# A change to a kernel

A Trainium2 kernel in raw Bass. Each change is traced through the code before it is run; then its result is given, and at the end why.

## The inputs

From the reference program:

~~~python
D_MODEL = 1024
BATCH = 1
SEQ = 1024
DEPTH = 1
HEAD_DIM = 64
D_ATTN = D_MODEL // 2
N_HEADS = D_ATTN // HEAD_DIM
DILATED_GROUPS = ((128, 1), (512, 4), (2048, 16))
N_GROUPS = len(DILATED_GROUPS)
N_QKV = 3 * N_GROUPS * N_HEADS * HEAD_DIM
D_HYENA = D_MODEL // 2
HYENA_ORDER = 2
FILTER_EMB = 33
FILTER_WIDTH = 64
DECAY_TARGET = 1e-2
FAST_DECAY_PCT = 0.3
SLOW_DECAY_PCT = 1.5
N_IN = N_QKV + D_ATTN + 3 * D_HYENA + D_HYENA + 2 * D_MODEL
DEEPNORM_ALPHA = (2 * DEPTH) ** 0.25
DEEPNORM_BETA = (8 * DEPTH) ** -0.25
LN_EPS = 1e-5
D_MIX = D_MODEL
SSM_WIDTH = D_MIX // 2
SSM_GROUP = 16
SSM_GROUPS = SSM_WIDTH // SSM_GROUP
SSM_STATE = 64
MLA_HEADS = 4
QK_NOPE = 128
QK_ROPE = 64
QK_DIM = QK_NOPE + QK_ROPE
V_HEAD = 128
MLA_WIDTH = MLA_HEADS * V_HEAD
Q_LORA = 256
KV_LORA = 128
PLE_DIM = 256
ROPE_THETA = 10000.0
Q_BLOCK = 128
RMS_EPS = 1e-6
DT_MIN = 1e-3
DT_MAX = 1e-1
MAX_POS_OFFSET = 4096
DEEPNORM_ALPHA_2 = (2 * DEPTH) ** 0.25
D_IN = sum(IN_SPLITS)
def setup_inputs(seed=0):
    out = dict(first_inputs(seed))
    for name, value in second_inputs(seed + 1).items():
        if name != "x":
            out[name + "_2"] = value
    return out
def setup_inputs(seed=0):
    import zlib
    import numpy as np
    out = dict(_drawn_inputs(seed))
    spreads = {}
    factors = {'b_ada': 4.304,
     'b_in': 5.459,
     'conv_b': 4.704,
     'filt_bias': 3.695,
     'b_out': 8.0,
     'ln_b': 5.656,
     'ln_emb_b_2': 2.901,
     'a_re_2': 64.0,
     'a_im_2': 64.0,
     'log_dt_2': 64.0,
     'b_re_2': 64.0,
     'b_im_2': 64.0,
     'c_re_2': 64.0,
     'c_im_2': 64.0,
     'w_glu_2': 7.655,
     'b_glu_2': 64.0,
     'q_norm_g_2': 8.0,
     'kv_norm_g_2': 8.0,
     'ln_b_2': 2.841}
    for name, (base, spread) in spreads.items():
        noise = np.random.default_rng([zlib.crc32(name.encode()), seed]).standard_normal(out[name].shape)
        drawn = base * np.exp(spread * noise) if base else spread * noise
        out[name] = __import__('jax').numpy.asarray(drawn.astype(out[name].dtype))
    for name, factor in factors.items():
        out[name] = (out[name] * factor).astype(out[name].dtype)
    return out
~~~

## The kernel

This version passes the check below. Parts that the changes do not touch are left out, as marked.

~~~python
import math
from contextlib import ExitStack
import numpy as np
import concourse.bass as bass
from concourse import mybir
fp32 = mybir.dt.float32
fp32r = mybir.dt.float32r
i32 = mybir.dt.int32
ALU = mybir.AluOpType
ACT = mybir.ActivationFunctionType
AX = mybir.AxisListType
P = 128
ARENA = 52400
S = 1024
D = 1024
KT = D // P
NT = S // P
HD = 64
CH = 512
N_QKV = 4608
COL_GATTN = N_QKV
COL_HY = COL_GATTN + CH
COL_R = COL_HY + 4 * CH
# ... lines 24 to 41 left out
    for name, n, k, roots, scale in (("B", 512, 256, math.pi * (2 * np.arange(256) + 1) / 512, 2 / 512 / 4),
                                     ("N", 256, 128, math.pi * (2 * np.arange(128) + 1) / 256, 2 / 256 / 8),
                                     ("C", 256, 256, 2 * math.pi * np.arange(256) / 256, 1 / 256 / 8)):
# ... lines 45 to 87 left out
        self.nc, self.io = nc, io
        self.ctx = ExitStack()
        self.A = self.ctx.enter_context(nc.sbuf_tensor("arena", [P, ARENA], fp32))
        self.base = nc.sbuf_base - ARENA * 4
        self.PS = self.ctx.enter_context(nc.psum_tensor("banks", [P, 8, 512], fp32))
        self.phase_sems = []
        self.out_done = self.ctx.enter_context(nc.semaphore("out_done"))
    def at(self, off, *dims):
        assert off + int(np.prod(dims)) <= ARENA, (off, dims)
        return self.shaped(self.A[:, off:off + int(np.prod(dims))], dims)
    def part(self, name, off, *dims):
        n = int(np.prod(dims))
        assert off + n <= ARENA, (off, n)
        t = self.nc.alloc_sbuf_tensor_at(name, [P, n], fp32r, offset=self.base + 4 * off)
        return self.shaped(t[:, :], dims)
# ... lines 103 to 118 left out
def split_product(nc, out, lhs, rhs, start, stop):
    (lh, ll), (rh, rl) = lhs, rhs
    nc.tensor.matmul(out, ll, rh, start=start, stop=False)
    nc.tensor.matmul(out, lh, rl, start=False, stop=False)
    return nc.tensor.matmul(out, lh, rh, start=False, stop=stop)
def bcast_rows(ap1d, n=P):
    return ap1d.partition_broadcast(n)
IDENT = 0
COLS1 = 128
COLS2 = COLS1 + 128
MODT = COLS2 + 64
GATE = MODT + 16
MLPC = GATE + 1024
HT = 1408
# ... lines 133 to 135 left out
N_COLS1 = 120
def reduced_sine_argument(nc, link, out, x, k, quarter=0.0):
# ... lines 138 to 149 left out
def prepare(K):
    nc, io = K.nc, K.io
# ... lines 152 to 162 left out
    ident, hT, modT, gate = K.at(IDENT, P), K.at(HT, KT, S), K.at(MODT, 16), K.at(GATE, D)
    cols1, cols2 = K.at(COLS1, N_COLS1), K.at(COLS2, 64)
    PS = K.PS
    with ExitStack() as ctx:
# ... lines 167 to 173 left out
        block = ctx.enter_context(nc.Block())
# ... lines 175 to 191 left out
        def _(pool):
            nc.gpsimd.memset(rows[:, :, :], 0.0).then_inc(zero_ready, 1)
            w = io["w_ada"][0].rearrange("(k p) n -> p k n", p=P)
            for c in range(6):
                if c >= 2:
                    pool.wait_ge(mod_done, c - 1)
                pool.dma_start(wada[:, c % 2, :, :], w[:, :, c * 512:(c + 1) * 512]).then_inc(wada_in[c % 2], 16)
        @block.scalar
        def _(act):
            act.wait_ge(var_ready, 1)
            nc.scalar.activation(std, mv[:, :, 1], ACT.Sqrt).then_inc(std_ready, 1)
            act.wait_ge(modT_ready, 1)
            for n in range(16):
                k, h = n // 2, n % 2
                act.wait_ge(tr_done, n + 1)
                nc.scalar.activation(hT[:, k, h * 512:(h + 1) * 512], PS[:, n % 4, :], ACT.Identity,
                                     bias=modT[:, k:k + 1], scale=modT[:, 8 + k:9 + k]).then_inc(hT_ready, 1)
        @block.vector
        def _(dve):
            chain = Count(order)
            def link(ins, signal=chain):
                signal.by(ins)
                dve.wait_ge(signal.sem, signal.n)
# ... lines 215 to 229 left out
            for i in range(NT):
                nc.vector.tensor_scalar(xr[:, i, :], xr[:, i, :], mv[:, i, 0:1], std[:, i:i + 1],
                                        ALU.subtract, ALU.mult).then_inc(norm_ready, 1)
# ... lines 233 to 243 left out
        def _(pe):
            pe.wait_ge(row_in, 16 * 10)
            nc.tensor.transpose(PS[:, 7, 0:128], rows[:, 0, :], ident)
            nc.tensor.transpose(PS[:, 7, 128:256], rows[:, 1, :], ident).then_inc(rows_tr, 1)
# ... lines 248 to 270 left out
LF = X1T + 4096
HS = LF + 8192
FWORK = HS + 18 * 512
GHY = FWORK + 10240
class FilterNetwork:
    def __init__(self, K):
        self.K, nc, io = K, K.nc, K.io
# ... lines 278 to 281 left out
    def load(self, pool):
        io, put = self.K.io, self.small_in
        for n, name in enumerate(("filt_b1", "filt_b2", "filt_b3", "filt_freq")):
            pool.dma_start(self.mlpc[0:HD, n:n + 1], io[name].rearrange("o (p a) -> p (o a)", a=1)).then_inc(put, 16)
        pool.dma_start(self.posT[0:33, :], io["posT"]).then_inc(put, 16)
        pool.dma_start(self.wf[0:33, 0, :], io["filt_w1"][0]).then_inc(put, 16)
        pool.dma_start(self.wf[0:HD, 1, :], io["filt_w2"][0]).then_inc(put, 16)
        pool.dma_start(self.wf[0:HD, 2, :], io["filt_w3"][0]).then_inc(put, 16)
    def pe(self, pe, layer):
        nc, PS = self.K.nc, self.K.PS
# ... lines 292 to 304 left out
        nc, PS = self.K.nc, self.K.PS
# ... lines 306 to 315 left out
    def act(self, act, layer):
        act.wait_ge(self.arg, layer + 1)
        dst = self.h3 if layer == 2 else self.hA
        self.K.nc.scalar.activation(dst[0:HD, :], self.hA[0:HD, :], ACT.Sin).then_inc(self.sin, 1)
class HyenaProjections:
    def __init__(self, K, name, first, x2=None, ghy=None):
        self.K, self.x2, self.ghy = K, x2, ghy
        self.tiles = list(range(first, first + 8))
        self.wt, self.pb, self.ub = K.at(HS, 4, KT, P), K.at(HS + 4096, 2, S + 2), K.at(HS + 4096 + 2 * (S + 2), 2, S)
        self.hT, self.cols1, self.ident = K.at(HT, KT, S), K.at(COLS1, N_COLS1), K.at(IDENT, P)
        self.rows_of = [K.at(ZV, 8, CH), K.at(X1T, 8, CH)]
        s = lambda n: K.sem(name + n)
        self.w_in = [s(f"w_in{b}") for b in range(4)]
        self.proj_done, self.p_ready, self.conv_done, self.tr_done, self.z_ready, self.border_ready = (
            s(n) for n in ("proj", "p_ready", "conv", "tr", "z", "border"))
    def load(self, sp, conv):
        w = self.K.io["w_in"][0].rearrange("(k p) n -> p k n", p=P)
        for n, t in enumerate(self.tiles):
            if n >= 4:
                sp.wait_ge(self.proj_done, n - 3)
            c0 = COL_HY + t * P
            sp.dma_start(self.wt[:, n % 4, :, :], w[:, :, c0:c0 + P]).then_inc(self.w_in[n % 4], 16)
            if n >= 3:
                for t in {3: range(0, 4), 4: range(4, 6), 5: range(6, 10), 6: range(10, 16)}.get(n, ()):
                    conv.load_decay(sp, t)
    def project(self, pe, n):
        nc, PS = self.K.nc, self.K.PS
        pe.wait_ge(self.w_in[n % 4], 16 * (n // 4 + 1))
# ... lines 344 to 351 left out
        nc, PS = self.K.nc, self.K.PS
# ... lines 353 to 360 left out
    def take_projection(self, act, n):
        nc, PS, t = self.K.nc, self.K.PS, self.tiles[n]
# ... lines 363 to 365 left out
        bias = self.cols1[:, COL_HY // P + t:COL_HY // P + t + 1]
# ... lines 367 to 373 left out
    def take_rows(self, act, n):
        nc, PS = self.K.nc, self.K.PS
# ... lines 376 to 378 left out
        dst = self.rows_of[self.tiles[n] // 4][:, :, (self.tiles[n] % 4) * P:(self.tiles[n] % 4 + 1) * P]
# ... lines 380 to 398 left out
LEAVES = {"P": (4, 0, 2), "M": (4, 4, 2), "B": (4, 8, 2), "N": (2, 12, 1), "C": (2, 14, 2)}
# ... lines 400 to 403 left out
def spectrum_pair(H, name, q):
    kt, first, pairs = LEAVES[name]
    return H[:, first + q, :], H[:, first + pairs + q, :]
class LongConvolution:
    def __init__(self, K, order_no):
        self.K, self.order_no, io = K, order_no, K.io
# ... lines 410 to 419 left out
        self.w_in, self.dec_in, self.mat_in = s("w_in"), [s(f"dec_in{b}") for b in range(4)], [s("mat_in0"), s("mat_in1")]
# ... lines 421 to 424 left out
    def matrix(self, n):
        rows, cols = self.K.io[self.matrices[n]].shape
        return self.mat[:, n % 2, 0:rows // P * cols].rearrange("p (k c) -> p k c", c=cols)
    def used_after(self, stage, name):
        kt, first, pairs = LEAVES[name]
# ... lines 430 to 433 left out
    def load_filter(self, sp):
        io = self.K.io
        for d in range(2):
            c0 = self.order_no * 1024 + d * CH
            sp.dma_start(self.w4[0:HD, d, :], io["filt_w4"][0, :, c0:c0 + CH]).then_inc(self.w_in, 16)
        sp.dma_start(self.bias_row[0:1, :], io["filt_bias"][0, self.order_no:self.order_no + 1, :]).then_inc(self.w_in, 16)
# ... lines 440 to 448 left out
    def filter_rows(self, pe, t0, t1):
        if t0 == 0:
            pe.wait_ge(self.w_in, 48)
# ... lines 452 to 456 left out
    def forward(self, pe, n, name, neg_in, cyc_in, mm_sem, bank_free):
        kt, first, pairs = LEAVES[name]
        ins, m = leaf_inputs(name, [neg_in[:, i, :] for i in range(8)], [cyc_in[:, i, :] for i in range(8)]), self.matrix(n)
# ... lines 460 to 484 left out
    def inverse(self, pe):
        nc, PS, H, job = self.K.nc, self.K.PS, self.H, 0
        for n, name in enumerate(NAMES):
            kt, first, pairs = LEAVES[name]
# ... lines 489 to 505 left out
    def take_filter_spectra(self, act):
        t = 0
        for name in NAMES:
            for q in range(LEAVES[name][2]):
                for dst in spectrum_pair(self.H, name, q):
                    act.wait_ge(self.hs_mm, t + 1)
                    self.K.nc.scalar.copy(dst, self.K.PS[:, t % 8, :]).then_inc(self.hs_ready, 1)
                    t += 1
    def take_inverse(self, act):
        nc, PS, job = self.K.nc, self.K.PS, 0
        for name in NAMES:
            out_tiles = self.K.io["inv_" + name].shape[1] // P
            act.wait_ge(self.zs_ready, 9)
            for i in range(out_tiles if self.order_no == 0 else 4):
                act.wait_ge(self.iv_mm, job + 1)
                if self.order_no == 0:
                    nc.scalar.copy(self.rec_of[name][:, i, :], PS[:, job % 8, :]).then_inc(self.iv_ready, 1)
                else:
                    dst = self.rec_of[name][:, :, i * P:(i + 1) * P]
                    nc.scalar.copy(dst, PS[:, job % 8, 0:out_tiles * P].rearrange("p (a b) -> p a b", b=P)).then_inc(self.iv_ready, 1)
# ... lines 526 to 533 left out
        for lo, hi in ((0, 2), (4, 6)):
            link(nc.vector.scalar_tensor_tensor(v[:, hi:hi + 2, :], v[:, hi:hi + 2, :], -R2, v[:, lo:lo + 2, :], ALU.mult, ALU.add))
            link(nc.vector.scalar_tensor_tensor(v[:, lo:lo + 2, :], v[:, lo:lo + 2, :], 2.0, v[:, hi:hi + 2, :], ALU.mult, ALU.subtract))
    def decay_rows(self, dve, t0, t1):
        for t in range(t0, t1):
            dve.wait_ge(self.f_mm, t + 1)
            dve.wait_ge(self.dec_in[t % 4], 16 * (t // 4 + 1))
            dst = (self.neg if t < 8 else self.cyc)[:, t % 8, :]
            self.K.nc.vector.tensor_tensor(dst, self.K.PS[:, 4 + t % 2, :], self.dec[:, t % 4, :], ALU.mult).then_inc(self.f_ready, 1)
# ... lines 543 to 558 left out
    def multiply_spectra(self, dve, link):
        nc, PS, H, tmp, pair = self.K.nc, self.K.PS, self.H, self.tmp, 0
        dve.wait_ge(self.hs_ready, 18)
        for name in NAMES:
            kt, first, pairs = LEAVES[name]
            for q in range(pairs):
# ... lines 565 to 571 left out
                hr, hi = spectrum_pair(H, name, q)
# ... lines 573 to 577 left out
                nc.vector.tensor_tensor(hi, tmp[:, 2, :], tmp[:, 3, :], ALU.add).then_inc(self.zs_ready, 1)
    def recombine(self, dve, link):
# ... lines 580 to 584 left out
        link(nc.vector.scalar_tensor_tensor(Am[:, 2:4, :], Am[:, 2:4, :], 2.0, Am[:, 0:2, :], ALU.mult, ALU.subtract))
# ... lines 586 to 590 left out
def hyena(K):
    nc = K.nc
    x2, ghy, yT = K.at(X1T, 4, S), K.at(GHY, 4, S), K.at(X1T, 4, S)
    with ExitStack() as ctx:
# ... lines 595 to 599 left out
        block = ctx.enter_context(nc.Block())
        @block.sync
        def _(sp):
            for o in range(2):
                if o == 1:
                    sp.wait_ge(lc[0].zs_mm, 18)
                lc[o].load_filter(sp)
                if o == 1:
                    sp.wait_ge(lc[0].iv_mm, lc[0].jobs)
                hy[o].load(sp, lc[o])
        @block.gpsimd
        def _(pool):
            net.load(pool)
            lc[0].load_matrices(pool)
            pool.wait_ge(lc[0].iv_mm, lc[0].jobs)
            lc[1].load_matrices(pool)
# ... lines 616 to 639 left out
        def _(act):
            for o in range(2):
                act.wait_ge(hy[o].border_ready, 1)
                for n in range(8):
                    hy[o].take_projection(act, n)
                    if n >= 2:
                        hy[o].take_rows(act, n - 2)
                    if o == 0 and n < 3:
                        net.act(act, n)
                hy[o].take_rows(act, 6)
                hy[o].take_rows(act, 7)
                lc[o].take_filter_spectra(act)
                lc[o].take_inverse(act)
        @block.vector
        def _(dve):
            chain = Count(order)
            def link(ins, signal=chain):
                signal.by(ins)
                dve.wait_ge(signal.sem, signal.n)
# ... lines 659 to 678 left out
            lc[1].recombine(dve, link)
            for c in range(4):
                yc = lc[1].z[:, :, c * P:(c + 1) * P]
# ... lines 682 to 687 stand in the diff
UNITS = 32
def unit_kind(u):
    return u < 16, (u % 16) // 2, u % 2
def first_key(i):
    return min(max(P * i - 64, 0), S - 256)
V_TILES = ([(0, 0, 1), (0, 128, 1)] + [(0, 64 + P * m, 1) for m in range(7)] + [(0, 768, 1), (0, 896, 1)]
           + [(1, c + 512 * half, 4) for c in range(4) for half in range(2)] + [(2, r, 8) for r in range(8)])
V_GROUPS = [list(range(g, min(g + 4, len(V_TILES)))) for g in range(0, len(V_TILES), 4)]
def unit_blocks(u):
    strided, i, _ = unit_kind(u)
    if strided:
        return [V_TILES.index((1, i % 4, 4)), V_TILES.index((1, i % 4 + 512, 4)), V_TILES.index((2, i, 8))]
# ... lines 700 to 716 stand in the diff
    st_a = K.at(o, 8, 2, 66); o += 1056
    nm = K.at(o, 4); o += 4
    mx = K.at(o, 16); o += 16
# ... lines 720 to 726 stand in the diff
    halves = 2 * TILES
    def tile_column(T):
        j, t = T // TILES, T % TILES
        return (36 + j) if t == 9 else (t // 3) * 12 + (t % 3) * 4 + j
    def dest(T):
        j, t = T // TILES, T % TILES
        return gat[:, j % 2, :] if t == 9 else (vT[:, t - 6, :] if t >= 6 else qk[:, j % 2, t, :])
    def projections(j):
        after = [[] for _ in range(UNITS + 1)]
        if j + 1 < pairs:
            for n in range(halves):
                after[min(2 * n, UNITS) if n < 16 else UNITS].append((j + 1) * halves + n)
        return after
    def bank_of_t(j, n):
        g = j * 41 + n
# ... lines 742 to 747 stand in the diff
        s_done, s_taken, nm_ready, exp_done, pv_done, o_ready = s("s_done"), s("s_taken"), s("nm"), s("exp"), s("pv"), s("o")
        sums_out, sums_in, comb_d, comb_e, comb_done, y_ready = s("sums_out"), s("sums_in"), s("comb_d"), s("comb_e"), s("comb"), s("y")
# ... lines 750 to 782 stand in the diff
                if g >= 2:
                    pe.wait_ge(t_taken, g - 1)
                for i, src in enumerate(sources):
                    last = nc.tensor.transpose(PS[:, b, i * P:(i + 1) * P], src, ident)
                last.then_inc(t_done, 1)
            def scores(j, u):
                U = UNITS * j + u
                strided, i, h = unit_kind(u)
                if U >= 2:
                    pe.wait_ge(s_taken, U - 1)
                head = slice(64 * h, 64 * h + 64)
                q = lambda g: qk[head, j % 2, g, :]
                k = lambda g: qk[head, j % 2, 3 + g, :]
                b = PS[:, U % 2, :]
# ... lines 797 to 800 left out
                    k0 = first_key(i)
                    last = nc.tensor.matmul(b[:, 0:256], q(0)[:, i * P:(i + 1) * P], k(0)[:, k0:k0 + 256], start=True, stop=True)
                last.then_inc(s_done, 1)
# ... lines 804 to 810 stand in the diff
                pe.wait_ge(t_taken, bank_of_t(j, 7 + u)[0] + 1)
                if U >= 2:
                    pe.wait_ge(o_ready, U - 1)
                blocks = unit_blocks(u)
                for b, v in enumerate(blocks):
                    last = nc.tensor.matmul(PS[:, 4 + U % 2, 0:HD], pt[:, U % 2, b * P:(b + 1) * P], vrows[:, v, h * HD:(h + 1) * HD],
# ... lines 817 to 820 left out
            for j in range(pairs):
# ... lines 822 to 835 left out
                    project(n)
                pe.wait_ge(comb_done, j + 1)
                for g in range(2):
# ... lines 839 to 850 stand in the diff
            def stats_of(u):
                strided, i, h = unit_kind(u)
                return (st_b if strided else st_a)[:, i, h, :]
            def exponentials(j, u):
# ... lines 855 to 866 stand in the diff
                if j >= 1:
                    act.wait_ge(sums_out, 16 * j)
                    act.wait_ge(comb_done, j)
# ... lines 870 to 878 left out
                nc.scalar.activation(ex, ex, ACT.Exp, scale=0.125).then_inc(comb_e, 1)
# ... lines 880 to 882 left out
        def _(dve):
# ... lines 884 to 886 left out
            def link(ins, signal=chain):
                signal.by(ins)
                dve.wait_ge(signal.sem, signal.n)
            def take_scores(j, u):
                U = UNITS * j + u
                strided, i, h = unit_kind(u)
                n = 384 if strided else 256
                col = 768 + 384 * (i // 4) if strided else 256 * (0 if i == 0 else 2 if i == NT - 1 else 1)
                st = (st_b if strided else st_a)[:, i, h, :]
# ... lines 896 to 902 stand in the diff
            def take_transposes(j, n, dst, wait=None):
                g, b = bank_of_t(j, n)
                dve.wait_ge(t_done, g + 1)
                cols = dst.shape[1] * (dst.shape[2] if len(dst.shape) == 3 else 1)
                src = PS[:, b, 0:cols]
# ... lines 908 to 920 stand in the diff
                if j >= 1:
                    dve.wait_ge(sums_out, 16 * j)
                for u in range(UNITS + 1):
                    if u < UNITS:
                        take_scores(j, u)
                    if u >= 1:
                        U = UNITS * j + u - 1
                        if U >= 2:
                            dve.wait_ge(pv_done, U - 1)
                        n = 384 if unit_kind(u - 1)[0] else 256
                        dst = pt[:, U % 2, 0:n]
                        nc.vector.tensor_copy(dst, take_transposes(j, 6 + u, dst)).then_inc(t_taken, 1)
# ... lines 933 to 936 left out
                link(nc.vector.tensor_tensor(ex[:, 0, :], pick(st_a, 65), mx, ALU.subtract))
                link(nc.vector.tensor_tensor(ex[:, 1, :], pick(back, 65), mx, ALU.subtract), diff)
# ... lines 939 to 945 left out
                for n, st in enumerate((st_a, back)):
                    v = st[:, :, :, 0:HD].rearrange("p r h c -> p (r h) c")
                    link(nc.vector.tensor_tensor(v, v, ex[:, n, :].unsqueeze(2).to_broadcast([P, 16, HD]), ALU.mult))
                    if n == 1:
# ... lines 950 to 957 stand in the diff
MWT = LF
MERGED = 34176
WOUT_A, WOUT_B = MERGED + 8192, MERGED - 4096
# ... lines 961 to 973 stand in the diff
    w_slots = K.at(MWT, 2, SLOT)
    w = io["w_in"][0].rearrange("(k p) n -> p k n", p=P)
# ... lines 976 to 998 stand in the diff
        def _(sp):
            for u in range(units):
                k, a = u % KT, u // KT
                if u >= 2:
                    sp.wait_ge(r_mm, 2 * (u - 1))
                    sp.wait_ge(y_mm, 2 * (u - 1))
                c0 = COL_R + a * D + k * P
                sp.dma_start(w_slots[:, u % 2, 0:KT * P].rearrange("p (c n) -> p c n", n=P), w[:, :, c0:c0 + P]).then_inc(w_in[u % 2], 16)
                sp.dma_start(w_slots[:, u % 2, KT * P:SLOT].rearrange("p (c n) -> p c n", n=P), wy[a][:, :, k * P:(k + 1) * P]).then_inc(w_in[u % 2], 16)
# ... lines 1008 to 1013 stand in the diff
                u, h = n // 2, n % 2
                a, b = u // KT, 2 * (n % 4)
                half = slice(h * 512, (h + 1) * 512)
                cols = lambda c: tuple(v[:, c * P:(c + 1) * P] for v in w_parts[u % 2])
                if n >= 4:
                    pe.wait_ge(merged_ready, n - 3)
# ... lines 1020 to 1028 stand in the diff
                for c in range(4):
                    last = split_product(nc, PS[:, b + 1, :], cols(KT + c), tuple(v[:, c % 2, half] for v in y_parts[a][c // 2]), c == 0, c == 3)
                last.then_inc(y_mm, 1)
        @block.scalar
        def _(act):
# ... lines 1034 to 1039 stand in the diff
                round_part(item)
            for n in range(2 * units):
                u = n // 2
# ... lines 1043 to 1045 left out
                col = COL_R // P + u
                nc.scalar.activation(sg[:, n % 4, :], PS[:, 2 * (n % 4), :], ACT.Sigmoid, bias=cols1[:, col:col + 1]).then_inc(sig_ready, 1)
# ... lines 1048 to 1050 left out
        def _(dve):
            chain = Count(order)
            def link(ins, signal=chain):
                signal.by(ins)
                dve.wait_ge(signal.sem, signal.n)
            def rest(item):
                dve.wait_ge(hi_ready, items.index(item) + 1)
                operand, hi, lo = views(item)
                nc.vector.tensor_tensor(lo, operand, hi.bitcast(fp32), ALU.subtract).then_inc(rest_ready, 1)
            for item in start:
                rest(item)
            for n in range(2 * units):
# ... lines 1063 to 1073 left out
                if h == 0 and u >= 1 and u + 1 < units:
                    rest(("w", u + 1))
# ... lines 1076 to 1078 left out
class RowNorm:
    def __init__(self, nc, dve, link, stat, var_signal, std_sem):
        self.nc, self.dve, self.link, self.stat, self.var, self.std = nc, dve, link, stat, var_signal, std_sem
    def __call__(self, row, gamma, beta, final=None):
# ... lines 1083 to 1089 left out
        self.link(nc.vector.tensor_scalar(row, row, st[:, 12:13], st[:, 15:16], ALU.subtract, ALU.mult))
        self.link(nc.vector.tensor_tensor(row, row, gamma, ALU.mult))
        self.link(nc.vector.tensor_tensor(row, row, beta, ALU.add), *([final] if final else []))
def first_output(K):
    nc, io, PS = K.nc, K.io, K.PS
# ... lines 1095 to 1098 left out
    gate, merged, ident = K.at(GATE, D), K.at(MERGED, KT, S), K.at(IDENT, P)
    wout = [K.at(WOUT_A, 4, D), K.at(WOUT_B, 4, D)]
    x2r, x2T = K.at(X2R, NT, D), K.at(X2T, KT, S)
    x_class = io["x"][0].rearrange("(n r) d -> n r d", r=8)
    with ExitStack() as ctx:
# ... lines 1104 to 1107 left out
        block = ctx.enter_context(nc.Block())
        @block.gpsimd
        def _(pool):
            for r in range(NT):
                pool.wait_ge(t_read, r + 1)
                nc.gpsimd.tensor_tensor(work[:, r % 2, :], work[:, r % 2, :], gate, ALU.mult).then_inc(gated, 1)
        @block.sync
        def _(sp):
            for k in range(4):
                sp.dma_start(wout[0][:, k, :], io["w_out"][0][k * P:(k + 1) * P, :]).then_inc(wout_in[k], 16)
            for n, v in enumerate((io["b_out"][0], io["ln_g"][0], io["ln_b"][0], io["ln_emb_g_2"], io["ln_emb_b_2"])):
                sp.dma_start(vec[:, n, :], bcast_rows(v)).then_inc(vec_in, 16)
            for r in range(NT):
                if r >= 2:
                    sp.wait_ge(x_used, r - 1)
                sp.dma_start(xin[:, r % 2, :], x_class[:, r, :]).then_inc(x_in[r % 2], 16)
# ... lines 1124 to 1151 left out
        def _(act):
            def take_columns(r):
                for g in range(2):
                    n = 2 * r + g
                    act.wait_ge(tr, n + 1)
                    nc.scalar.copy(x2T[:, 4 * g:4 * g + 4, r:S:8], PS[:, 4 + n % 4, :].rearrange("p (a b) -> p a b", b=P)).then_inc(tr_taken, 1)
            for r in range(NT):
                for n in range(2 * r, 2 * r + 2):
                    act.wait_ge(var, n + 1)
                    nc.scalar.activation(stat[:, 15:16], stat[:, 14:15], ACT.Sqrt).then_inc(std, 1)
                if r >= 1:
                    take_columns(r - 1)
            take_columns(NT - 1)
# ... lines 1165 to 1167 left out
            def link(ins, signal=chain):
                signal.by(ins)
                dve.wait_ge(signal.sem, signal.n)
# ... lines 1171 to 1189 left out
TC = 8
NCH = S // TC
def s5_states(K):
    nc, io, PS = K.nc, K.io, K.PS
    ident, cols2, x2T = K.at(IDENT, P), K.at(COLS2, 64), K.at(X2T, KT, S)
# ... lines 1195 to 1199 left out
    M, U = K.at(S5M, 2, 16, P), K.at(S5U, 2, 16, P)
# ... lines 1201 to 1218 left out
    are, aim = cols2[:, 0:16], cols2[:, 16:32]
    over_c = lambda a: a.unsqueeze(2).to_broadcast([P, 16, 16])
    with ExitStack() as ctx:
# ... lines 1222 to 1227 left out
        v_mm, v_read, h_ready, y_mm, y_ready, gelu_done = s("v_mm"), s("v_read"), s("h"), s("y_mm"), s("y"), s("gelu")
        block = ctx.enter_context(nc.Block())
# ... lines 1230 to 1245 left out
        def _(pool):
            pool.wait_ge(w_tr, 8)
            nc.gpsimd.memset(K.at(S5M, 4096), 0.0).then_inc(m_clear, 1)
        @block.tensor
        def _(pe):
# ... lines 1251 to 1278 left out
            for n in range(8):
                pe.wait_ge(w_ready, n + 1)
                q, g2 = n // 2, n % 2
                half = slice(64 * g2, 64 * g2 + 64)
# ... lines 1283 to 1287 left out
            for n in range(8):
                pe.wait_ge(k_ready, n + 1)
                q, ri = n // 2, n % 2
                for i in range(4):
                    j = 4 * q + i
                    for g2 in range(2):
                        half = slice(64 * g2, 64 * g2 + 64)
# ... lines 1295 to 1297 left out
            for n in range(8):
# ... lines 1299 to 1301 left out
                half = slice(64 * g2, 64 * g2 + 64)
# ... lines 1303 to 1310 left out
        def _(act):
            act.wait_ge(dt_ready, 1)
            nc.scalar.activation(v["dt"], v["dt"], ACT.Exp).then_inc(aorder, 1)
# ... lines 1314 to 1317 left out
            for t in range(TC):
                act.wait_ge(xs_mm, t + 1)
                nc.scalar.copy(xs[:, :, t, :], PS[:, t % 6, :].rearrange("p (g c) -> p g c", c=16)).then_inc(xs_ready, 1)
            act.wait_ge(c_tr, 1)
            for n in range(8):
                act.wait_ge(u_tr, n + 1)
                nc.scalar.copy(U[:, n % 2, 4 * (n // 2):4 * (n // 2) + 4, :], PS[:, n, :].rearrange("p (a b) -> p a b", b=P)).then_inc(u_ready, 1)
            for n in range(8):
                act.wait_ge(w_tr, n + 1)
                nc.scalar.copy(W[:, 4 * (n // 2):4 * (n // 2) + 4, n % 2, :], PS[:, n, :].rearrange("p (a b) -> p a b", b=P)).then_inc(w_ready, 1)
            for n in range(8):
                act.wait_ge(k_mm, n + 1)
                nc.scalar.copy(Ksb[0:16, n % 2, 4 * (n // 2):4 * (n // 2) + 4, :], PS[0:16, n, :].rearrange("p (a b) -> p a b", b=P)).then_inc(k_ready, 1)
            for q in range(4):
                act.wait_ge(y_ready, 2 * q + 2)
# ... lines 1333 to 1335 left out
        def _(dve):
            chain = Count(order)
            def link(ins, signal=chain):
                signal.by(ins)
                dve.wait_ge(signal.sem, signal.n)
# ... lines 1341 to 1427 left out
            for q in range(4):
# ... lines 1429 to 1432 left out
                for n, (a, b) in enumerate(((vr, c), (vi, sn_), (vi, c), (vr, sn_))):
                    ins = nc.vector.tensor_tensor(tmp[:, n, :, :], a, b, ALU.mult)
                    if n < 3:
                        chain.by(ins)
                    else:
                        ins.then_inc(v_read, 1)
# ... lines 1439 to 1457 left out
            for n in range(8):
                q, g2 = n // 2, n % 2
                dve.wait_ge(y_mm, n + 1)
                for i in range(4):
                    g = 2 * (4 * q + i) + g2
                    dst = xs[:, g, :, :]
                    src = PS[:, n, i * P:(i + 1) * P].rearrange("p (t c) -> p t c", c=16)
                    last = nc.vector.tensor_tensor(dst, dst, src, ALU.add)
                last.then_inc(y_ready, 1)
CQT, CKVT, KRT, YMT = VECS, VECS + 2048, VECS + 3072, VECS + 4096
ROPE = VECS + 8192
YG, YGT, YST, GMT, SECW = 28032, 32128, 36224, 40320, 44416
RMS_EPS = 1e-6
def project_second(K):
    nc, io, PS = K.nc, K.io, K.PS
    ident, cols2, x2T = K.at(IDENT, P), K.at(COLS2, 64), K.at(X2T, KT, S)
# ... lines 1474 to 1485 left out
    wlat, wt, wglu = K.at(SECW, KT, 448), K.at(SECW + 3584, 2, KT, P), K.at(SECW + 3584 + 2048, 4, CH)
    w = io["w_in_2"][0].rearrange("(k p) n -> p k n", p=P)
    col_of = lambda T: CH + T * P if T < 4 else 2 * CH + 448 + (T - 4) * P
    with ExitStack() as ctx:
        s = lambda n: K.sem("p2_" + n)
        lat_in, glu_in, w_in, small_in, order = s("lat_in"), s("glu_in"), [s("w_in0"), s("w_in1")], s("small_in"), s("order")
# ... lines 1492 to 1494 left out
        block = ctx.enter_context(nc.Block())
        @block.sync
        def _(sp):
            sp.dma_start(posr[0:NT, :].bitcast(i32), io["positions_2"].rearrange("o (i p) -> (o i) p", p=P)).then_inc(small_in, 16)
            sp.dma_start(invf, bcast_rows(io["inv_freq"])).then_inc(small_in, 16)
            sp.dma_start(wlat, w[:, :, 2 * CH:2 * CH + 448]).then_inc(lat_in, 16)
            for T in range(8):
                if T >= 2:
                    sp.wait_ge(proj_mm, 2 * (T - 1))
                sp.dma_start(wt[:, T % 2, :, :], w[:, :, col_of(T):col_of(T) + P]).then_inc(w_in[T % 2], 16)
                if T == 1:
                    sp.dma_start(wglu, io["w_glu_2"][0].rearrange("(k p) n -> p k n", p=P)).then_inc(glu_in, 16)
        @block.tensor
        def _(pe):
# ... lines 1509 to 1515 left out
            nc.tensor.transpose(PS[:, 7, 0:NT], posf[0:NT, :], ident[0:NT, 0:NT]).then_inc(pos_tr, 1)
# ... lines 1517 to 1523 left out
            def project(n):
                T, h = n // 2, n % 2
                pe.wait_ge(w_in[T % 2], 16 * (T // 2 + 1))
# ... lines 1527 to 1596 left out
            def link(ins, signal=chain):
                signal.by(ins)
                dve.wait_ge(signal.sem, signal.n)
# ... lines 1600 to 1638 left out
    nc, io, PS = K.nc, K.io, K.PS
    ident = K.at(IDENT, P)
# ... lines 1641 to 1647 left out
    sb, pt = K.at(SECW + 2048, 2, S), K.at(SECW + 4096, 2, S)
# ... lines 1649 to 1652 left out
    mx, nm, l, rl = K.at(o, 32), K.at(o + 32, 32), K.at(o + 64, 32), K.at(o + 96, 32)
# ... lines 1654 to 1667 left out
        w_in, causal_in, order = s("w_in"), s("causal_in"), s("order")
        up_mm, up_ready, r_mm, r_ready, rt, rt_ready = s("up_mm"), s("up"), s("r_mm"), s("r"), s("rt"), s("rt_ready")
        s_done, s_taken, nm_ready, exp_done, t_done, t_taken, pv_done, o_ready, rl_ready = (s(n) for n in ("s", "s_taken", "nm", "exp", "t", "t_taken", "pv", "o", "rl"))
        block = ctx.enter_context(nc.Block())
        @block.sync
        def _(sp):
            sp.dma_start(wuq, io["w_uq_2"][0].rearrange("(k p) (h n) -> p k h n", p=P, h=4)).then_inc(w_in, 16)
            sp.dma_start(wukv, io["w_ukv_2"][0].rearrange("p (h n) -> p h n", h=4)).then_inc(w_in, 16)
            sp.dma_start(causal, io["causal"]).then_inc(causal_in, 16)
# ... lines 1677 to 1718 left out
            def transposes(g):
                kind, which, b0, b1 = t_jobs[g]
                if g >= 2:
                    pe.wait_ge(t_taken, g - 1)
                for b in range(b0, b1):
                    src = sb[:, which % 2, b * P:(b + 1) * P] if kind == "p" else orow[:, b, :]
                    last = nc.tensor.transpose(PS[:, 4 + g % 2, (b - b0) * P:(b - b0 + 1) * P], src, ident)
                last.then_inc(t_done, 1)
# ... lines 1727 to 1773 left out
            def link(ins, signal=chain):
                signal.by(ins)
                dve.wait_ge(signal.sem, signal.n)
# ... lines 1777 to 1826 left out
    nc, io, PS = K.nc, K.io, K.PS
    ident = K.at(IDENT, P)
# ... lines 1829 to 1841 left out
        block = ctx.enter_context(nc.Block())
        @block.sync
        def _(sp):
            sp.dma_start(prow, io["p_2"][0, 0].rearrange("(n r) e -> n r e", r=8)).then_inc(p_in, 16)
            sp.dma_start(wout, io["w_out_2"][0].rearrange("(k p) n -> p k n", p=P)).then_inc(wout_in, 16)
            sp.dma_start(wpp, io["w_pp_2"][0].rearrange("(k p) n -> p k n", p=P)).then_inc(wpp_in, 16)
            sp.dma_start(wpg, io["w_pg_2"][0].rearrange("(k p) n -> p k n", p=P)).then_inc(wpg_in, 16)
            for n, name in enumerate(("ln_g_2", "ln_b_2")):
                sp.dma_start(vec[:, n, :], bcast_rows(io[name][0])).then_inc(vec_in, 16)
            for r in range(NT):
                sp.wait_ge(row_ready, r + 1)
                sp.dma_start(out_class[:, r, :], x2r[:, r, :]).then_inc(K.out_done, 16)
            sp.wait_ge(K.out_done, 16 * NT)
# ... lines 1855 to 1919 left out
            def link(ins, signal=chain):
                signal.by(ins)
                dve.wait_ge(signal.sem, signal.n)
# ... lines 1923 to 1938 left out
    K = Kernel(nc, io)
# ... lines 1940 to 1961 left out
    arrays, io = {}, {}
# ... lines 1963 to 1965 left out
        io[name] = nc.dram_tensor(f"in_{name}", a.shape, mybir.dt.from_np(a.dtype), kind="ExternalInput").ap()
# ... lines 1967 to 1970 left out
~~~

## The check

Each version is built for the chip and then run in the instruction-level simulator with its race detector on. The run must end, and the outputs must be finite and agree with the reference within bounds. A version can fail by a data race, a semaphore race, a deadlock, NaN or inf, wrong values, a read of memory that it has not written, or a refusal by the build. The simulator fills memory that was never written with NaN and refuses most reads of bytes that still belong to an earlier tile.

## Change 1, to the kernel above

~~~diff
--- before.py
+++ after.py
@@ -682,6 +682,7 @@
                 blocks = lambda a: a.rearrange("p (a b) -> p a b", b=P)
                 link(nc.vector.tensor_tensor(blocks(yT[:, c, :]), yc, blocks(x2[:, c, :]), ALU.mult))
                 link(nc.vector.tensor_tensor(yT[:, c, :], yT[:, c, :], ghy[:, c, :], ALU.mult))
+HT_HI = 42368
 YATT, YHY = ZV, X1T
 SLOPES = [2.0 ** (-(h + 1)) for h in range(8)]
 TILES = 10
@@ -700,17 +701,22 @@
     return [V_TILES.index((0, first_key(i), 1)), V_TILES.index((0, first_key(i) + P, 1))]
 def dilated_attention(K):
     nc, io, PS = K.nc, K.io, K.PS
-    o = LF
-    wt = K.at(o, 2, KT, P); o += 2 * 1024
+    o = YATT
+    w_slots = K.at(o, 2, KT * P)
+    w_parts = [(K.part(f"da_w{j}_hi", o + (2 + j) * KT * P, KT * P), K.part(f"da_w{j}_rest", o + j * KT * P, KT * P)) for j in range(2)]
+    o += 4 * KT * P
+    vrows = K.at(o, 27, P); o += 27 * P
+    assert YATT + 4096 <= YHY
     qk = K.at(o, 2, 6, S); o += 12 * S
     vT = K.at(o, 3, S); o += 3 * S
     gat = K.at(o, 2, S); o += 2 * S
-    vrows = K.at(o, 27, P); o += 27 * P
-    dist = K.at(o, 1536); o += 1536
     bias = K.at(o, 2, 1536); o += 3072
-    sb = K.at(o, 3, 384); o += 3 * 384
     st_b = K.at(o, 8, 2, 66); o += 1056
     outs = K.at(o, NT, P); o += NT * P
+    sb = [K.at(o, 384)]; o += 384
+    assert o <= HT_HI
+    o = HT_HI + KT * S
+    sb += [K.at(o, 384), K.at(o + 384, 384)]; o += 768
     back = K.at(o, 8, 2, 66); o += 1056
     o = H3
     pt = K.at(o, 2, 384); o += 768
@@ -720,7 +726,9 @@
     ex = K.at(o, 2, 16); o += 32
     den = K.at(o, 16); o += 16
     assert o <= FREE1
-    yT, hT, cols1, ident = K.at(YATT, 4, S), K.at(HT, KT, S), K.at(COLS1, N_COLS1), K.at(IDENT, P)
+    hT, cols1, ident = K.at(HT, KT, S), K.at(COLS1, N_COLS1), K.at(IDENT, P)
+    K.h_parts = [(K.part(f"h{c}_hi", HT_HI + 2 * S * c, 2, S), K.part(f"h{c}_rest", HT + 2 * S * c, 2, S)) for c in range(KT // 2)]
+    K.branches = nc.dram_tensor("branches", (2, P, 4 * S), fp32, kind="Internal").ap()
     w = io["w_in"][0].rearrange("(k p) n -> p k n", p=P)
     scratch = nc.dram_tensor("strided_sums", (S, 132), fp32, kind="Internal").ap()
     pairs = 4
@@ -742,6 +750,7 @@
         return g, 2 + g % 2
     with ExitStack() as ctx:
         s = lambda n: K.sem("da_" + n)
+        h_hi, h_rest, w_hi, w_rest, yhy_out, y_out = s("h_hi"), s("h_rest"), s("w_hi"), s("w_rest"), s("yhy_out"), s("y_out")
         w_in, dist_in = [s(f"w_in{b}") for b in range(2)], s("dist_in")
         proj_mm, proj_ready, order = s("proj_mm"), s("proj_ready"), s("order")
         t_done, t_taken, bias_ready = s("t_done"), s("t_taken"), s("bias")
@@ -750,33 +759,60 @@
         block = ctx.enter_context(nc.Block())
         @block.sync
         def _(sp):
-            sp.dma_start(dist, io["dist"]).then_inc(dist_in, 16)
             def load(T):
                 if T >= 2:
                     sp.wait_ge(proj_mm, 2 * (T - 1))
                 c0 = tile_column(T) * P
-                sp.dma_start(wt[:, T % 2, :, :], w[:, :, c0:c0 + P]).then_inc(w_in[T % 2], 16)
-            for T in range(TILES * pairs):
+                sp.dma_start(w_slots[:, T % 2, :].rearrange("p (k n) -> p k n", n=P), w[:, :, c0:c0 + P]).then_inc(w_in[T % 2], 16)
+            load(0)
+            load(1)
+            sp.dma_start(K.branches[1], K.at(YHY, 4 * S)).then_inc(yhy_out, 16)
+            for h in range(2):
+                sp.dma_start(bias[:, h, :], io["dist"]).then_inc(dist_in, 16)
+            for T in range(2, TILES * pairs):
                 load(T)
+            sp.wait_ge(yhy_out, 16)
         @block.gpsimd
         def _(pool):
+            def rest(T):
+                pool.wait_ge(w_hi, T + 1)
+                hi, lo = w_parts[T % 2]
+                nc.gpsimd.tensor_tensor(lo, w_slots[:, T % 2, :], hi.bitcast(fp32), ALU.subtract).then_inc(w_rest, 1)
+            def output(j):
+                pool.wait_ge(y_ready, j + 1)
+                pool.dma_start(K.branches[0][:, j * S:(j + 1) * S], gat[:, j % 2, :]).then_inc(y_out, 16)
+            for T in range(TILES):
+                rest(T)
             for j in range(pairs):
+                more = [TILES * (j + 1) + t for t in range(TILES)] if j + 1 < pairs else []
+                for T in more[:4]:
+                    rest(T)
+                if j >= 1:
+                    output(j - 1)
+                for T in more[4:6]:
+                    rest(T)
                 pool.wait_ge(o_ready, UNITS * j + 16)
                 pool.dma_start(scratch.rearrange("(n r) c -> n r c", r=8), st_b.rearrange("p r h c -> p r (h c)")).then_inc(sums_out, 16)
                 pool.wait_ge(sums_out, 16 * (j + 1))
                 if j >= 1:
                     pool.wait_ge(comb_done, j)
                 pool.dma_start(back.rearrange("p r h c -> p r (h c)"), scratch.rearrange("(i p) c -> p i c", p=P)).then_inc(sums_in, 16)
+                for T in more[6:]:
+                    rest(T)
+            output(pairs - 1)
+            pool.wait_ge(y_out, 16 * pairs)
         @block.tensor
         def _(pe):
             def project(n):
                 T, h = n // 2, n % 2
-                pe.wait_ge(w_in[T % 2], 16 * (T // 2 + 1))
+                pe.wait_ge(w_rest, T + 1)
                 if n >= 2:
                     pe.wait_ge(proj_ready, n - 1)
                 for k in range(KT):
-                    last = nc.tensor.matmul(PS[:, 6 + h, :], wt[:, T % 2, k, :], hT[:, k, h * 512:(h + 1) * 512],
-                                            start=(k == 0), stop=(k == KT - 1))
+                    if T == 0 and k % 2 == 0:
+                        pe.wait_ge(h_rest, 4 * h + k // 2 + 1)
+                    last = split_product(nc, PS[:, 6 + h, :], tuple(v[:, k * P:(k + 1) * P] for v in w_parts[T % 2]),
+                                         tuple(v[:, k % 2, h * 512:(h + 1) * 512] for v in K.h_parts[k // 2]), k == 0, k == KT - 1)
                 last.then_inc(proj_mm, 1)
             def transposes(j, n, sources):
                 g, b = bank_of_t(j, n)
@@ -804,7 +840,7 @@
             def prob_transposes(j, u):
                 U = UNITS * j + u
                 pe.wait_ge(exp_done, U + 1)
-                transposes(j, 7 + u, [sb[:, U % 3, b * P:(b + 1) * P] for b in range(len(unit_blocks(u)))])
+                transposes(j, 7 + u, [sb[U % 3][:, b * P:(b + 1) * P] for b in range(len(unit_blocks(u)))])
             def values(j, u):
                 U = UNITS * j + u
                 _, _, h = unit_kind(u)
@@ -839,12 +875,17 @@
                     transposes(j, 39 + g, [outs[:, i, :] for i in range(4 * g, 4 * g + 4)])
         @block.scalar
         def _(act):
+            def round_weights(T):
+                act.wait_ge(w_in[T % 2], 16 * (T // 2 + 1))
+                nc.scalar.copy(w_parts[T % 2][0], w_slots[:, T % 2, :]).then_inc(w_hi, 1)
             def take_projection(n):
                 T, h = n // 2, n % 2
                 t = T % TILES
+                if h == 0 and T >= 1 and T + 1 < TILES * pairs:
+                    round_weights(T + 1)
                 act.wait_ge(proj_mm, n + 1)
                 if t == 9 and T // TILES >= 2:
-                    act.wait_ge(y_ready, T // TILES - 1)
+                    act.wait_ge(y_out, 16 * (T // TILES - 1))
                 c = tile_column(T)
                 nc.scalar.activation(dest(T)[:, h * 512:(h + 1) * 512], PS[:, 6 + h, :], ACT.Silu if t == 9 else ACT.Identity,
                                      bias=cols1[:, c:c + 1]).then_inc(proj_ready, 1)
@@ -855,12 +896,19 @@
                 U = UNITS * j + u
                 n = 384 if unit_kind(u)[0] else 256
                 act.wait_ge(nm_ready, U + 1)
-                nc.scalar.activation(sb[:, U % 3, 0:n], sb[:, U % 3, 0:n], ACT.Exp, bias=nm[:, U % 4:U % 4 + 1], scale=0.125,
+                nc.scalar.activation(sb[U % 3][:, 0:n], sb[U % 3][:, 0:n], ACT.Exp, bias=nm[:, U % 4:U % 4 + 1], scale=0.125,
                                      accum_out=stats_of(u)[:, 64:65]).then_inc(exp_done, 1)
             def take_output(j, u):
                 U = UNITS * j + u
                 act.wait_ge(pv_done, U + 1)
                 nc.scalar.copy(stats_of(u)[:, 0:HD], PS[:, 4 + U % 2, 0:HD]).then_inc(o_ready, 1)
+            round_weights(0)
+            for h in range(2):
+                for c in range(4):
+                    half = slice(h * 512, (h + 1) * 512)
+                    nc.scalar.copy(K.h_parts[c][0][:, :, half], hT[:, 2 * c:2 * c + 2, half]).then_inc(h_hi, 1)
+                if h == 0:
+                    round_weights(1)
             for n in range(halves):
                 take_projection(n)
             for j in range(pairs):
@@ -896,7 +944,7 @@
                 dve.wait_ge(s_done, U + 1)
                 if U >= 3:
                     dve.wait_ge(t_done, bank_of_t((U - 3) // UNITS, 7 + (U - 3) % UNITS)[0] + 1)
-                nc.vector.tensor_tensor_reduce(out=sb[:, U % 3, 0:n], in0=PS[:, U % 2, 0:n], in1=bias[:, h, col:col + n],
+                nc.vector.tensor_tensor_reduce(out=sb[U % 3][:, 0:n], in0=PS[:, U % 2, 0:n], in1=bias[:, h, col:col + n],
                                                scale=1.0, scalar=-3e38, op0=ALU.add, op1=ALU.max, accum_out=st[:, 65:66]).then_inc(s_taken, 1)
                 dve.wait_ge(s_taken, U + 1)
                 nc.vector.tensor_scalar(nm[:, U % 4:U % 4 + 1], st[:, 65:66], -0.125, None, ALU.mult).then_inc(nm_ready, 1)
@@ -908,13 +956,19 @@
                 if len(dst.shape) == 3:
                     src = src.rearrange("p (a b) -> p a b", a=dst.shape[1])
                 return src
+            for n in range(8):
+                c, half = n % 4, slice(n // 4 * 512, (n // 4 + 1) * 512)
+                hi, lo = K.h_parts[c]
+                dve.wait_ge(h_hi, n + 1)
+                nc.vector.tensor_tensor(lo[:, :, half], hT[:, 2 * c:2 * c + 2, half], hi[:, :, half].bitcast(fp32), ALU.subtract).then_inc(h_rest, 1)
             for j in range(pairs):
                 if j == 0:
-                    dve.wait_ge(dist_in, 16)
+                    dve.wait_ge(dist_in, 32)
+                    dve.wait_ge(yhy_out, 16)
                 else:
                     dve.wait_ge(s_taken, UNITS * j)
                 for h in range(2):
-                    link(nc.vector.tensor_scalar(bias[:, h, :], dist, -8.0 * SLOPES[2 * j + h], None, ALU.mult))
+                    link(nc.vector.tensor_scalar(bias[:, h, :], bias[:, h, :], -8.0 * SLOPES[h] if j == 0 else SLOPES[2] / SLOPES[0], None, ALU.mult))
                 for g, tiles in enumerate(V_GROUPS):
                     dst = vrows[:, tiles[0]:tiles[-1] + 1, :]
                     nc.vector.tensor_copy(dst, take_transposes(j, g, dst)).then_inc(t_taken, 1)
@@ -950,8 +1004,8 @@
                         link(nc.vector.tensor_tensor(outs.rearrange("p r (h c) -> p (r h) c", h=2), v,
                                                      st_a[:, :, :, 0:HD].rearrange("p r h c -> p (r h) c"), ALU.add), done)
                 for g in range(2):
-                    dst = yT[:, j, g * 512:(g + 1) * 512]
-                    ins = nc.vector.tensor_tensor(dst, take_transposes(j, 39 + g, dst), gat[:, j % 2, g * 512:(g + 1) * 512], ALU.mult)
+                    dst = gat[:, j % 2, g * 512:(g + 1) * 512]
+                    ins = nc.vector.tensor_tensor(dst, take_transposes(j, 39 + g, dst), dst, ALU.mult)
                     ins.then_inc(t_taken, 1)
                 dve.wait_ge(t_taken, bank_of_t(j, 40)[0] + 1)
                 nc.vector.memset(mx[:, 0:1], 0.0).then_inc(y_ready, 1)
@@ -961,13 +1015,12 @@
 def merge_branches(K):
     nc, io, PS = K.nc, K.io, K.PS
     SLOT = KT * P + 4 * P
-    HT_HI, Y_HI = MERGED + KT * S, MWT + 4 * SLOT
+    Y_HI = MWT + 4 * SLOT
     Y_HI = [Y_HI + 4 * S, Y_HI]
     W_HI = MWT + 2 * SLOT
     Y = [YATT, YHY]
-    assert HT_HI + 8192 <= ARENA and Y_HI[0] + 4096 <= MERGED and WOUT_B == Y_HI[0] and YHY + 4096 <= MWT
+    assert MERGED + 8192 <= HT_HI and Y_HI[0] + 4096 <= MERGED and WOUT_B == Y_HI[0] and YHY + 4096 <= MWT
     cols1, merged, sg = K.at(COLS1, N_COLS1), K.at(MERGED, KT, S), K.at(H3, 4, 512)
-    h_parts = [(K.part(f"mg_h{c}_hi", HT_HI + 2 * S * c, 2, S), K.part(f"mg_h{c}_rest", HT + 2 * S * c, 2, S)) for c in range(KT // 2)]
     y_parts = [[(K.part(f"mg_y{a}{c}_hi", Y_HI[a] + 2 * S * c, 2, S), K.part(f"mg_y{a}{c}_rest", Y[a] + 2 * S * c, 2, S))
                 for c in range(2)] for a in range(2)]
     w_parts = [(K.part(f"mg_w{j}_hi", W_HI + SLOT * j, SLOT), K.part(f"mg_w{j}_rest", MWT + SLOT * j, SLOT)) for j in range(2)]
@@ -976,23 +1029,19 @@
     wy = [io[name][0].rearrange("(k p) n -> p k n", p=P) for name in ("w_proj_attn", "w_proj_hyena")]
     wout = io["w_out"][0].rearrange("(k p) n -> p k n", p=P)
     units = 2 * KT
-    start = ([("w", 0)] + [("h", 0, c) for c in range(4)] + [("y", 0, 0, c) for c in range(2)] + [("h", 1, c) for c in range(4)]
-             + [("y", 0, 1, c) for c in range(2)] + [("w", 1)] + [("y", 1, h, c) for h in range(2) for c in range(2)])
+    start = [("w", 0), ("w", 1)] + [("y", a, h, c) for a in range(2) for h in range(2) for c in range(2)]
     items = start + [("w", u) for u in range(2, units)]
     def views(item):
         if item[0] == "w":
             j = item[1] % 2
             return w_slots[:, j, :], *w_parts[j]
-        if item[0] == "h":
-            _, h, c = item
-            source, parts = K.at(HT + 2 * S * c, 2, S), h_parts[c]
-        else:
-            _, a, h, c = item
-            source, parts = K.at(Y[a] + 2 * S * c, 2, S), y_parts[a][c]
+        _, a, h, c = item
+        source, parts = K.at(Y[a] + 2 * S * c, 2, S), y_parts[a][c]
         return tuple(v[:, :, h * 512:(h + 1) * 512] for v in (source, *parts))
     with ExitStack() as ctx:
         s = lambda n: K.sem("mg_" + n)
         w_in, hi_ready, rest_ready, wout_in = [s("w_in0"), s("w_in1")], s("hi"), s("rest"), s("wout_in")
+        y_in = [s("y_in0"), s("y_in1")]
         r_mm, y_mm, sig_ready, merged_ready, order = s("r_mm"), s("y_mm"), s("sig"), s("merged"), s("order")
         block = ctx.enter_context(nc.Block())
         @block.sync
@@ -1008,6 +1057,10 @@
                 if u == KT + 2:
                     sp.dma_start(K.at(WOUT_B, 4, D), wout[:, 4:8, :]).then_inc(wout_in, 16)
             sp.wait_ge(wout_in, 16)
+        @block.gpsimd
+        def _(pool):
+            for a in range(2):
+                pool.dma_start(K.at(Y[a], 4 * S), K.branches[a]).then_inc(y_in[a], 16)
         @block.tensor
         def _(pe):
             for n in range(2 * units):
@@ -1020,9 +1073,7 @@
                 if h == 0:
                     pe.wait_ge(rest_ready, items.index(("w", u)) + 1)
                 for c in range(KT):
-                    if u == 0 and c % 2 == 0:
-                        pe.wait_ge(rest_ready, items.index(("h", h, c // 2)) + 1)
-                    last = split_product(nc, PS[:, b, :], cols(c), tuple(v[:, c % 2, half] for v in h_parts[c // 2]), c == 0, c == KT - 1)
+                    last = split_product(nc, PS[:, b, :], cols(c), tuple(v[:, c % 2, half] for v in K.h_parts[c // 2]), c == 0, c == KT - 1)
                 last.then_inc(r_mm, 1)
                 if u % KT == 0:
                     pe.wait_ge(rest_ready, items.index(("y", a, h, 1)) + 1)
@@ -1034,6 +1085,8 @@
             def round_part(item):
                 if item[0] == "w":
                     act.wait_ge(w_in[item[1] % 2], 32 * (item[1] // 2 + 1))
+                else:
+                    act.wait_ge(y_in[item[1]], 16)
                 operand, hi, _ = views(item)
                 nc.scalar.copy(hi, operand).then_inc(hi_ready, 1)
             for item in start:
~~~

### Trace

1. The hunks in order.
- `HT_HI = 42368` becomes a constant.
- Attention layout starts at `YATT`: `w_slots`, fp32r `w_parts`, `vrows`, `qk` onward; `dist` is removed; `sb` becomes three pieces.
- `K.h_parts` and DRAM `K.branches` are added; `yT` is removed.
- Six semaphores: `h_hi`, `h_rest`, `w_hi`, `w_rest`, `yhy_out`, `y_out`.
- SP: stores `YHY` to `branches[1]`, loads `dist` into both `bias` halves.
- Pool: `rest(T)`, and `output(j)` storing `gat` to `branches[0]`.
- PE `project`: `split_product` into banks 6, 7, waiting on `w_rest`, `h_rest`.
- ACT: `round_weights`, copies into `h_parts`; the gate wait moves from `y_ready` to `y_out`.
- DVE: `h` rests, in-place `bias` scaling, result written into `gat`.
- `merge_branches`: "h" items removed, `Y[a]` reloaded under `y_in`.

2. Space. From `YATT`: 4096 weights, 3456 `vrows`, 12288 `qk`, 3072 `vT`, 2048 `gat`, 3072 `bias`, 1056, 1024, 384 give 30496 words. `ZV` is among the left-out lines, so `o <= HT_HI` cannot be summed exactly; `ZV = HT + 8192 = 9600` would give 40096. The upper part is printed: 42368 + 8192 = 50560, + 768 + 1056 = 52384 words = 209536 bytes against 52400 words = 209600 bytes, 64 bytes spare. `MERGED + 8192` = 34176 + 8192 = 42368, so the merge assert holds with equality and `HT_HI` keeps its old address, which the old merge code also shared with `WOUT_A`.

3. Does attention overwrite `YHY` before it is stored? `YHY >= YATT + 4096`; `rows_of` and `LF = X1T + 4096` point to `YHY = YATT + 4096`. Its 4096 words then cover `vrows` (4096..7552) and the first 640 words of `qk[:, 0, 0, :]` (7552..8192). The store is `sp.dma_start(K.branches[1], K.at(YHY, 4 * S)).then_inc(yhy_out, 16)`.
- `vrows` is written by DVE after `dve.wait_ge(yhy_out, 16)`. Closed.
- `qk[:, 0, 0, 0:512]` is written by ACT in `take_projection(0)`, with `dest(0) = qk[:, 0, 0, :]`. ACT has no `yhy_out` wait.

4. What stands before that ACT write? It waits on `proj_mm >= 1`. PE's `project(0)` waits on `w_rest >= 1` and `h_rest` 1..4. `w_rest` comes from Pool after `w_hi >= 1`, from ACT after `w_in[0] >= 16`; ACT also waited `w_in[1] >= 16`. Both loads were issued before the store. The `h_rest` increments come from the DVE loop printed above `for j in range(pairs)`, hence ahead of DVE's `yhy_out` wait. No link in this chain observes `yhy_out`. SP's own wait on it stands after the last `load(39)`. The Trainium skill, "DMA: Bandwidth & Descriptors", states that only the completion semaphore orders a DMA and that a shared queue is no substitute. `take_projection(1)` first runs `take` with h = 1, no `round_weights`, and writes columns 512..1024, of which 512..640 overlap too.

5. Step 3 depends on `YHY - YATT`. The printed lines give `LF = X1T + 4096`, `K.at(ZV, 8, CH)` of 4096 words, and the assert as an inequality; the definition of `X1T` is left out. The other bound: `HT = 1408` plus 8192 puts `ZV >= 9600` if it follows `hT`, and `YATT + 30496 <= 42368` gives `ZV <= 11872`. In merge, `Y_HI[0] = LF + 4*1536 + 4096` and `WOUT_B = 34176 - 4096 = 30080` are asserted equal, so `LF = 19840` and `X1T = 15744`. With `X1T = ZV + 4096`, `ZV = 11648`, and 11648 + 30496 = 42144 <= 42368, which fits and corrects the 9600 of step 2; the 2048 words between 9600 and 11648 match `H3` holding `sg` of 4 x 512. Any smaller `ZV` down to 9600 would push `YHY` further into `qk`. So `YHY` = 15744..19840, `qk` starts at 11648 + 7552 = 19200, and 640 words are shared: the DMA read and the ACT write of `qk[:, 0, 0, 0:512]` (19200..19712) are unordered.

6. Weight slots. `round_weights(T+1)` writes the hi part of slot (T+1)%2, last read by PE for tile T-1. ACT waits `w_in[..] >= 16*((T+1)//2+1)`, and `load(T+1)` waited `proj_mm >= 2T`, both halves of T-1. For T = 1: `load(2)` waits `proj_mm >= 2`. Pool's read of the old hi part precedes `w_rest`, which PE awaited. The in-place `lo` write follows ACT's read through `w_hi`. T = 38 rounds tile 39, the last. Ordered.

7. Pool order, deadlock? `rest(T+1)` needs `take_projection(2T)`. In pair j, halves n < 16 come after unit 2n. `more[:6]` ends with tile 5, rounded at half 8, unit 16; Pool then waits `o_ready >= 32j + 16`. Tile 6 is needed at half 12, unit 24, after the scratch DMAs, whose `comb_done >= j` belongs to the previous pair. Tile 0 of the next pair is rounded at half 18 of the previous batch. For j = 1 and 2, `output(j-1)` follows `more[:4]` (rounded at half 4, unit 8), by which time `y_ready >= j` is past. The interleaving on PE and ACT is left out; the printed lines show no cycle.

8. `y_out`. ACT waits `16*(j-1)` before rewriting `gat[:, j%2]`. For j = 2 it waits 16, output(0). Output(1) needs `y_ready >= 2`, at the end of pair 1, whose final PE transposes follow projections of pair 2; whether ACT's wait at half 18 precedes that depends on left-out lines: PE's half 19 waits `proj_ready >= n-1`, covering half 17 only. DVE's combination needs `comb_e` from ACT. A semaphore race here stays possible and late.

9. `bias`. j = 0 scales `dist` by -8*SLOPES[h] after `dist_in >= 32`, the full count of two DMAs. Later pairs multiply by 0.125/0.5 = 0.25, turning SLOPES[2j-2+h] into SLOPES[2j+h], exact in powers of two. `s_taken >= 32j` orders the rewrite after the reads.

10. `h_parts`. ACT copies in order (h, c), `h_hi` = 4h + c + 1; DVE uses `n % 4`, `n // 4`, matching; PE waits `4*h + k//2 + 1`. Nothing reads `hT` as plain fp32 after the in-place rest within the printed lines. `HT_HI..50560` is untouched until merge.

11. Operands. Pool's `tensor_tensor` stays in SBUF; whether an fp32r output is accepted on GpSimd, the Trainium skill does not say, which leaves a small chance of a refusal. All new DMAs use fp32 views on both sides, so none casts. In merge, ACT waits `y_in[a] >= 16` before reading `Y[a]`; the stores finished under the closing `yhy_out` and `y_out` waits. `rest_ready` indices follow `items`.

12. Weighing. The overlap of steps 3 to 5 lies at the first projection of the phase and lacks an ordering edge on every schedule, provided `X1T - ZV` is at least 4096 as asserted and `LF = 19840`. The store of 2 MiB would probably finish in time, but the detector goes by semaphores. The GpSimd fp32r refusal would come earlier but is unsupported; the `y_out` question comes later and is only possible. The forecast is a data race between the `YHY` store and ACT's first write to `qk`.

Verdict before the run: it fails with a data race (chance of passing: 17 in 100).

### Result

The version failed with a data race.

~~~text
RaceCondition: Single-core race (core 0)
WRITE(arena) without proper synchronization with prior op READ(arena) that updates da_yhy_out to 16, but this WRITE only waited on da_yhy_out >= 0 since its last clear or decrement (28 increments before that are not counted). The prior op is SDMA packets on HWDGE queue of SP (qSPDynamicHW) engines 0,1,2,3,4,5,6,7,8,9,10,11,12,13,14,15 (#71 on engine 0).
Prior Instruction I-2370 :  SP DMACopy out=[dt.float32@branches_set+524288:[[4096, 128], [1, 4096]]] in=[dt.float32@arena_set+15744:[[52400, 128], [1, 4096]]] queue=qSPDynamicHW mode=Copy oob_is_err=True cce_op=AluOpType.bypass single_packet=False ant_dge_precooked=True  update:S[da_yhy_out]+=16
Current Instruction I-6313 : ACT Activation wait:S[da_proj_mm]>=1 out=[dt.float32@arena_set+19200:[[52400, 128], [1, 512]]] in=[dt.float32@banks_set+3072:[[4096, 128], [1, 512]], dt.float32@arena_set+128:[[52400, 128], [1, 1]], 1, 0] func=ActivationFunctionType.Identity  update:S[da_proj_ready]++1
~~~

## Trying a fix

Steps 3 to 5: I-2370 is the YHY store reading from 15744, I-6313 is ACT's Activation into qk[:, 0, 0, 0:512] at 19200, waiting only da_proj_mm. ACT must wait yhy_out >= 16 before take_projection(0); that also covers columns 512:640, while DVE's vrows wait already exists.

~~~diff
--- before.py
+++ after.py
@@ -910,4 +910,5 @@
                 if h == 0:
                     round_weights(1)
+            act.wait_ge(yhy_out, 16)
             for n in range(halves):
                 take_projection(n)
~~~

The full count of the only DMA on yhy_out now precedes every ACT write to qk. SP issues that store after two loads that need no compute, so the wait closes no cycle, and no space changes. The remaining risk is a fault hidden behind the first one: the y_out counts, which likely hold because output(1) follows the rounding of tile 33, after ACT's wait for 16, or the merge reload. Chance of passing: 84 in 100.

The patched version passed the check.

The run confirms that ACT's wait for the full count removes the reported race and that no fault hidden behind it shows in the simulator; the patched version was not run on a chip. It cures the fault. It gives up the overlap of the store with ACT's first projection writes, while PE may still start halves 0 and 1. The forecast's "likely" for the `y_out` counts is not proven here for the wait on 32.

## Why change 1 failed

The Trainium skill, "DMA: Bandwidth & Descriptors", gives the rule: only the full count on a DMA's semaphore says that it has finished. In the earlier passing kernel `qk` lay above `LF`, clear of `YHY`, and no such store existed. On a chip a late store would carry projection values into `K.branches[1]` and from there into the merge; whether the timing ever allows it is not run.

The trace in hindsight. Steps 3 to 5 decided the case and hold. Step 10's "`HT_HI..50560` is untouched until merge" holds only for the other buffers: ACT writes the hi parts of `K.h_parts` there at the start of attention, and PE reads them in every `project`. Step 5 derived `LF = 19840` from an assert, but `ZV = X1T - 4096` and the `H3` fit rested on left-out lines; step 7 did too. Step 12's "would probably finish in time" was a guess, not run.

The build accepted the fp32r output on Pool, settling step 11's doubt. Step 8's `y_out` lines stand unchanged in the patched version and raised nothing in the simulator. Printed code closes that doubt for the wait on 16: `output(1)` follows `rest(33)`, which needs `round_weights(33)` from `take_projection(66 - 2)`, after the waits in halves 58 and 59. The same argument does not cover the wait on 32 in halves 78 and 79: `output(2)` follows `rest(39)`, which needs only `take_projection(76)`; that wait raised nothing in the passing run.

To carry over. When a change stores an SBUF region to DRAM so that new buffers can take its place, add up the offsets to list every buffer that overlaps it. Check that the first writer of each one, on each engine, has a path to the store's full semaphore count.
